# A change to a kernel

A Trainium2 kernel in Tile. Each change is traced through the code before it is run; then its result is given, and at the end why.

## The inputs

From the reference program:

~~~python
D_MODEL = 1024
BATCH = 1
SEQ = 2048
DEPTH = 1
DEC_BATCH = 1
DEC_SEQ = 32
PAST_LEN = 1024
CHUNK = 64
GDN_HEAD_DIM = 128
GDN_WIDTH = D_MODEL // 2
GDN_HEADS = GDN_WIDTH // GDN_HEAD_DIM
GDN_CONV = 4
QKV_COLS = 3 * GDN_WIDTH
S5_WIDTH = D_MODEL // 4
S5_GROUP = 16
S5_GROUPS = S5_WIDTH // S5_GROUP
S5_STATE = 64
CC_WIDTH = D_MODEL - GDN_WIDTH - S5_WIDTH
CC_KERNEL = 31
FFN_HIDDEN = -(-8 * D_MODEL // (3 * 256)) * 256
PLE_DIM = 256
OFF_Z = QKV_COLS
OFF_BA = OFF_Z + GDN_WIDTH
OFF_S5 = OFF_BA + 2 * GDN_HEADS
OFF_CC = OFF_S5 + S5_WIDTH
IN_COLS = OFF_CC + 2 * CC_WIDTH
kernel_name = 'hybrid_streaming_gdn_s5_conformer_step'
F32 = jnp.float32
_first_inputs = setup_inputs
_narrow_inputs = setup_inputs
~~~

## The kernel

This version passes the check below. Parts that the changes do not touch are left out, as marked.

~~~python
import math
from contextlib import ExitStack, contextmanager
import concourse.bass as bass
import concourse.tile as tile
from concourse import mybir
from concourse._compat import with_exitstack
F32 = mybir.dt.float32
F32R = mybir.dt.float32r
AF = mybir.ActivationFunctionType
ALU = mybir.AluOpType
AX = mybir.AxisListType
PSUM = bass.MemoryType.PSUM
DRAM = bass.MemoryType.DRAM
P = 128
TS = 32
BLK = 512
KD = 8
HID = 22
NH = 4
L5 = 8
TAPS = 31
NG = 4
HX = 8
WB = 3
TWO_PI = 2.0 * math.pi
MAGIC = 12582912.0
def chunks_of(n):
    c = -(-n // 512)
    w = n // c
    return [(i * w, w) for i in range(c)]
def pieces(c0, cn, hist):
    out = []
    a, b = c0, min(c0 + cn, BLK)
    if a < b:
        out.append((0, hist + a, b - a))
    a, b = max(c0, BLK), c0 + cn
    if a < b:
        out.append((a - c0, hist + BLK + hist + (a - BLK), b - a))
    return out
class Ctx:
    pass
def rsqrt_cols(G, pool, v, shape, tag):
# ... lines 43 to 47 left out
    y = pool.tile([P, fl], F32, tag=tag + "y", name="rsy")[:n]
    t = pool.tile([P, fl], F32, tag=tag + "t", name="rst")[:n]
    o = pool.tile([P, fl], F32, tag=tag + "o", name="rso")[:n]
# ... lines 51 to 54 left out
    return o
def split_scaled(G, hi, lo, src, g):
    nc = G.nc
    nc.scalar.activation(hi, src, AF.Copy, scale=g)
    nc.vector.scalar_tensor_tensor(lo, src, g, hi.bitcast(F32), op0=ALU.mult, op1=ALU.subtract)
def load_weight(G, src, K, name):
    nc = G.nc
    shp = [P] + (list(K) if isinstance(K, tuple) else [K]) + [P]
    with G.first():
        wr = G.wraw.tile(shp, F32, tag="wr", name=f"wr_{name}")
        nc.sync.dma_start(wr, src)
        wh = G.whi.tile(shp, F32R, tag="wh", name=f"wh_{name}")
        wl = G.wlo.tile(shp, F32R, tag="wl", name=f"wl_{name}")
        nc.scalar.activation(wh, wr, AF.Copy)
        nc.gpsimd.tensor_tensor(wl, wr, wh.bitcast(F32), op=ALU.subtract)
    return wh, wl
def dense(G, pool, tag, w, xh, xl, ks, c0, cn, start=True, stop=True, ps=None):
    nc = G.nc
    wh, wl = w
    if ps is None:
        ps = pool.tile([P, 512], F32, tag=tag, name="ps_d")
    K = len(ks)
    with G.later():
        _dense(nc, ps, wh, wl, xh, xl, ks, K, c0, cn, start, stop)
    return ps
def _dense(nc, ps, wh, wl, xh, xl, ks, K, c0, cn, start, stop):
    for p_, (a, x) in enumerate(((wh, xh), (wh, xl), (wl, xh))):
        for i, k in enumerate(ks):
            nc.tensor.matmul(ps[:, :cn], a[:, i, :], x(k)[:, c0:c0 + cn],
                             start=start and p_ == 0 and i == 0, stop=stop and p_ == 2 and i == K - 1)
def bcast_cols(G, pool, tag, cols, n, dst):
    nc = G.nc
    nw = n // P
    for w0 in range(0, nw, 4):
        m = min(4, nw - w0)
        ps = pool.tile([P, 512], F32, tag=tag, name="ps_bc")
# ... lines 91 to 93 left out
    if n % P:
        ps = pool.tile([P, 512], F32, tag=tag, name="ps_bc")
        nc.tensor.transpose(ps[:, :P], cols[:, nw:nw + 1].to_broadcast([P, P]), G.ident)
        nc.scalar.activation(dst[:, nw * P:n], ps[:, P - n % P:P], AF.Copy)
def rms_bcast(G, pool, pspool, tag, ssum, n, dst):
    nc = G.nc
    nw = -(-n // P)
    tl = n % P
    ps = pspool.tile([P, 512], F32, tag=tag, name="ps_ss")
# ... lines 103 to 106 left out
    v = pool.tile([P, 16], F32, tag="rms_v", name="rms_v")
    nc.vector.tensor_scalar(v[:, :nw], ps[:, :nw], 1.0 / (KD * P), 1e-6, op0=ALU.mult, op1=ALU.add)
    if tl:
        nc.tensor.matmul(ps[:tl, 32:33], ssum[:, n - tl:n], G.ones[:, :1], start=True, stop=True)
        vt = pool.tile([P, 1], F32, tag="rms_vt", name="rms_vt")
# ... lines 112 to 116 left out
def cmul(nc, tmp, ore, oim, are, aim, bre, bim, eng=None):
    e = eng or nc.vector
    t0, t1, t2, t3 = tmp
    e.tensor_tensor(t0, are, bre, op=ALU.mult)
    e.tensor_tensor(t1, aim, bim, op=ALU.mult)
    e.tensor_tensor(t2, are, bim, op=ALU.mult)
    e.tensor_tensor(t3, aim, bre, op=ALU.mult)
    e.tensor_tensor(ore, t0, t1, op=ALU.subtract)
    e.tensor_tensor(oim, t2, t3, op=ALU.add)
def exp_cols(G, pool, out, x, n, w, tag, em1=None):
    V = G.nc.vector
    def t(nm, dt=F32):
        return pool.tile([P, w], dt, tag=tag + nm, name="ex" + nm)[:n]
# ... lines 130 to 132 left out
    V.tensor_scalar(k, k, 127.0, None, op0=ALU.min)
# ... lines 134 to 141 left out
    V.scalar_tensor_tensor(p, p, 1.0, r, op0=ALU.add, op1=ALU.mult)
# ... lines 143 to 147 left out
        V.tensor_scalar(q, e, 1.0, None, op0=ALU.subtract)
        V.tensor_tensor(em1, p, e, op=ALU.mult)
        V.tensor_tensor(em1, em1, q, op=ALU.add)
    V.scalar_tensor_tensor(out, p, 1.0, e, op0=ALU.add, op1=ALU.mult)
def s5_init(G, A, tp, pspool):
    nc = G.nc
    V = nc.vector
    C = Ctx()
    cp = tp
    def t8(name, w=8):
        return tp.tile([P, w], F32, tag=name, name=name)
    def ld(ap, shape, name, pool=tp):
        t = pool.tile(shape, F32, tag=name, name=name)
        nc.sync.dma_start(t, ap)
        return t
# ... lines 163 to 176 left out
    V.tensor_tensor(th, lim, dt, op=ALU.mult)
# ... lines 178 to 180 left out
    E = ee[:, :8]
# ... lines 182 to 184 left out
    V.tensor_scalar(k, k, MAGIC, None, op0=ALU.subtract)
# ... lines 186 to 193 left out
    V.tensor_scalar(y, r, 0.5, None, op0=ALU.mult)
    y2 = t8("y2")
    V.tensor_tensor(y2, y, y, op=ALU.mult)
    def horner(coef, name):
        p = t8(name)
        V.tensor_scalar(p, y2, coef[-1], None, op0=ALU.mult)
        for c in reversed(coef[:-1]):
            V.scalar_tensor_tensor(p, p, c, y2, op0=ALU.add, op1=ALU.mult)
        return p
# ... lines 203 to 205 left out
    V.scalar_tensor_tensor(s, ps_, 1.0, y, op0=ALU.add, op1=ALU.mult)
    c = t8("c")
    V.tensor_scalar(c, pc_, 1.0, None, op0=ALU.add)
    ure = t8("ure")
    uim = t8("uim")
    V.scalar_tensor_tensor(uim, s, 2.0, c, op0=ALU.mult, op1=ALU.mult)
    V.tensor_tensor(ure, s, s, op=ALU.mult)
    V.tensor_scalar(ure, ure, -2.0, 1.0, op0=ALU.mult, op1=ALU.add)
    Lre = tp.tile([P, 9, 8], F32, tag="Lre", name="Lre")
    Lim = tp.tile([P, 9, 8], F32, tag="Lim", name="Lim")
# ... lines 216 to 219 left out
    q = [tp.tile([P, 32], F32, tag=f"q{i}", name=f"q{i}") for i in range(4)]
# ... lines 221 to 228 left out
    V.tensor_tensor(s2, s, s, op=ALU.mult)
# ... lines 230 to 233 left out
    V.tensor_tensor(den, lre, lre, op=ALU.mult)
    V.tensor_tensor(t, lim, lim, op=ALU.mult)
    V.tensor_tensor(den, den, t, op=ALU.add)
# ... lines 237 to 243 left out
    V.tensor_tensor(kre, kre, inv, op=ALU.mult)
    V.tensor_tensor(kim, kim, inv, op=ALU.mult)
    big = [tp.tile([P, 8, 144], F32, tag=f"big{i}", name=f"big{i}") for i in range(4)]
    sh = [P, 8, 16]
    Bre = tp.tile(sh, F32, tag="Bre", name="Bre")
    Bim = tp.tile(sh, F32, tag="Bim", name="Bim")
    bc = lambda x: x[:, :, None].to_broadcast(sh)
    cmul(nc, [x[:, :, :16] for x in big], Bre, Bim, bre0, bim0, bc(kre), bc(kim))
    C.Hre = cp.tile([P, 8, 9, 16], F32, tag="Hre", name="Hre")
    C.nHim = cp.tile([P, 8, 9, 16], F32, tag="nHim", name="nHim")
    Pre = tp.tile([P, 8, 8, 16], F32, tag="Pre", name="Pre")
    Pim = tp.tile([P, 8, 8, 16], F32, tag="Pim", name="Pim")
# ... lines 256 to 263 left out
    for nm, src in (("PTre", Pre), ("PTim", Pim)):
        d = cp.tile([P, 8, P], F32, tag=nm, name=nm)
        for j0 in (0, 4):
            pt = pspool.tile([P, 512], F32, tag="pm", name="ps_pt")
# ... lines 268 to 271 left out
    kg = tp.tile([16, 16, 8, 16], F32, tag="kg", name="kg")
    kgv = kg.rearrange("p (j h) l c -> p j h l c", h=2)
    for j0 in (0, 4):
        for h in range(2):
            hs = slice(h * 64, h * 64 + 64)
            pt = pspool.tile([P, 512], F32, tag="pm", name="ps_kg")
# ... lines 278 to 282 left out
    dd = tp.tile([16, 16, 16], F32, tag="dd", name="dd")
    V.tensor_tensor(dd, G.ident[:16, None, :16].to_broadcast([16, 16, 16]), d16[:, :, None].to_broadcast([16, 16, 16]), op=ALU.mult)
    V.tensor_tensor(kg[:, :, 0], kg[:, :, 0], dd, op=ALU.add)
    C.Toep = cp.tile([P, 16, P], F32, tag="Toep", name="Toep")
# ... lines 287 to 289 left out
    NC = G.UB * BLK // L5
    W = NC + TS // L5
    C.fre = cp.tile([P, 8, W], F32, tag="fre", name="fre")
    C.fim = cp.tile([P, 8, W], F32, tag="fim", name="fim")
# ... lines 294 to 311 left out
    V.tensor_tensor(a, a, b, op=ALU.add)
# ... lines 313 to 317 left out
    C.rho = G.cp.tile([P, 8], F32, tag="rho_c", name="rho_c")
    V.tensor_copy(C.rho, rho)
    C.rt = {}
    for w in (NC, W):
        t = cp.tile([P, 8, w], F32, tag=f"big{2 + (w == W)}", name=f"rt{w}")
# ... lines 323 to 327 left out
    for nm, src in (("PTre", C.PT[0]), ("PTim", C.PT[1]), ("Gre", C.Hre[:, :, 1:9]), ("Gim", C.nHim[:, :, 1:9]), ("Toep", C.Toep),
                    ("fre", C.fre), ("fim", C.fim), (f"rt{NC}", C.rt[NC]), (f"rt{W}", C.rt[W])):
        shp = list(src.shape) if len(src.shape) == 3 else [P, 8, P]
        d = G.dd.tile(shp, F32, tag="s5" + nm, name="s5" + nm)
        G.s5c[nm] = d
        nc.sync.dma_start(d if len(src.shape) == 3 else d.rearrange("p j (l c) -> p j l c", c=16), src)
    G.rho = C.rho
def s5_unit(G, A, u, wp, pspool):
    nc = G.nc
    V = nc.vector
    last = u == G.NU - 1
    NC = G.UB * BLK // L5
    NCT = NC + (TS // L5 if last else 0)
# ... lines 341 to 343 left out
    S1 = None if last else G.kp.tile([P, 8, 2], F32, tag="s5x", name="s5x")
    fin = [wp.tile([P, 8, 2], F32, tag=f"fin{i}", name=f"fin{i}") for i in range(2)] if last else None
    gq = wp.tile([P, 2, n], F32, tag="gq", name="gq")
    glu_w = wp.tile([P, 2, 256], F32, tag="glu", name="glu")
    nc.sync.dma_start(glu_w, A.glu_w)
    for jq in range(4):
        js = slice(jq * 2, jq * 2 + 2)
        def ld(nm, shape, src, tag=None):
            t = wp.tile(shape, F32, tag="c_" + (tag or nm), name="c_" + nm)
            nc.sync.dma_start(t, src)
            return t
        ug = wp.tile([P, 4, NCT], F32, tag="ug", name="ug")
        for l in range(L5):
            nc.sync.dma_start(ug[l * 16:(l + 1) * 16], us[7 - l][jq * 64:(jq + 1) * 64].rearrange("(g ch) c -> ch g c", ch=16))
        PT = [ld(x, [P, 2, P], G.s5c[x][:, js]) for x in ("PTre", "PTim")]
# ... lines 359 to 362 left out
        w = [wp.tile([P, 2, NCT], F32, tag=f"w{i}", name=f"w{i}") for i in range(2)]
        tm = [wp.tile([P, 2, NCT], F32, tag=f"tm{i}", name=f"tm{i}") for i in range(4)]
        for j0 in (0,):
            pv = []
            for ri in range(2):
                p_ = pspool.tile([P, 512], F32, tag="pm", name="ps_v")
# ... lines 369 to 380 left out
        X = [wp.tile([P, 2, NC + 1], F32, tag=f"X{i}", name=f"X{i}") for i in range(2)]
        XD = [wp.tile([P, 2, TS // L5 + 1], F32, tag=f"XD{i}", name=f"XD{i}") for i in range(2)] if last else None
        sc = []
        for i in range(2):
            starts = [(X, 0, X0)] + ([(XD, NC, G.st5)] if last else [])
            for XX, c, x0 in starts:
# ... lines 387 to 390 left out
                c4 = wp.tile([P, 2], F32, tag="c4", name="c4")
# ... lines 392 to 397 left out
        V.tensor_tensor(tm[0], sc[0], fre, op=ALU.mult)
        nc.gpsimd.tensor_tensor(tm[1], sc[1], fim, op=ALU.mult)
        V.tensor_tensor(tm[2], sc[1], fre, op=ALU.mult)
# ... lines 401 to 409 left out
        ys = wp.tile([P, 4, NCT], F32, tag="ys", name="ys")
        ysv = ys.rearrange("p (j h) c -> p j h c", h=2)
        for j0 in (0,):
            for h in range(2):
                hs = slice(h * 64, h * 64 + 64)
                p_ = pspool.tile([P, 512], F32, tag="pm", name="ps_y")
# ... lines 416 to 425 left out
        if jq % 2 == 0:
            yd = G.dp.tile([L5, P, NCT], F32, tag="yd", name="yd")
# ... lines 428 to 432 left out
        yf = wp.tile([P, n], F32, tag="yf", name="yf")
        nc.sync.dma_start(yf.rearrange("p (s c) -> p s c", s=L5), yd.rearrange("s p c -> p s c"))
        t = wp.tile([P, n], F32, tag="gu", name="gu")
# ... lines 436 to 438 left out
        nc.scalar.activation(t, t, AF.Tanh, scale=math.sqrt(2.0 / math.pi))
        nc.scalar.activation(yf, yf, AF.Copy, scale=0.25)
        V.scalar_tensor_tensor(gq[:, jh], t, 1.0, yf, op0=ALU.add, op1=ALU.mult)
    spc = 512 // NCT
    for j in range(2):
        yb = wp.tile([P, n], F32, tag="yf", name="yb")
        for s0 in range(0, L5, spc):
            s1 = min(s0 + spc, L5)
            c0, cn = s0 * NCT, (s1 - s0) * NCT
            p_ = pspool.tile([P, 512], F32, tag="pm", name="ps_glu")
            for k in range(2):
                nc.tensor.matmul(p_[:, :cn], glu_w[:, k, j * P:(j + 1) * P], gq[:, k, c0:c0 + cn], start=k == 0, stop=k == 1)
            t = wp.tile([P, 512], F32, tag="gu2", name="gu2")
# ... lines 452 to 461 left out
    G.s5x = S1
class PhaseA:
    def __init__(self, G, A, ctx):
        self.G, self.A = G, A
        nc = G.nc
        V = nc.vector
        E = lambda name, bufs=1, **k: ctx.enter_context(G.tc.tile_pool(name=name, bufs=bufs, side="left", reuse_waits="tile", **k))
# ... lines 469 to 471 left out
        def const(nm, shp, src):
            t = cp.tile(shp, F32, tag=nm, name=nm)
            nc.sync.dma_start(t, src)
            return t
        self.gm = const("gmix", [P, KD], A.norm_mix)
        self.cw = const("cw", [P, 12, 4], A.conv_w)
        V.tensor_scalar(self.cw, self.cw, 0.5, None, op0=ALU.mult)
        self.tails = cp.tile([P, 12, 3], F32, tag="tails", name="tails")
        nc.gpsimd.memset(self.tails, 0.0)
        self.taild = const("taild", [P, 12, 3], A.st_gconv)
    def conv(self, m, jj, b, hf, hl, bc, n, last, t0):
        G, A, wp = self.G, self.A, self.wp
        nc = G.nc
        V = nc.vector
        tails, taild, cw = self.tails, self.taild, self.cw
        w = load_weight(G, A.w_in[m], KD, "qkv")
        W = BLK + (3 + TS if last else 0)
        raw = wp.tile([P, W + 3], F32, tag="raw", name="raw")
# ... lines 490 to 499 left out
        acc = wp.tile([P, W], F32, tag="gacc", name="gacc")
# ... lines 501 to 503 left out
        th = wp.tile([P, W], F32, tag="gth", name="gth", bufs=1)
        nc.scalar.activation(th, acc, AF.Tanh)
        V.scalar_tensor_tensor(acc, th, 1.0, acc, op0=ALU.add, op1=ALU.mult)
# ... lines 507 to 509 left out
    def block(self, b):
        G, A, wp = self.G, self.A, self.wp
        nc = G.nc
        V = nc.vector
# ... lines 514 to 518 left out
        ssum = wp.tile([P, n], F32, tag="ssum", name="ssum", bufs=1)
        for k in ks:
            xk = wp.tile([P, n], F32, tag="xk", name="xk", bufs=4)
            nc.sync.dma_start(xk, A.xT[:, k, t0:t0 + n])
            a = self.xp.tile([P, n], F32R, tag="ah", name="hh")
            c = self.xp.tile([P, n], F32R, tag="al", name="hl")
# ... lines 525 to 529 left out
            else:
                sq = wp.tile([P, n], F32, tag="sq", name="sq", bufs=1)
                nc.scalar.activation(sq, xk, AF.Square)
                nc.gpsimd.tensor_tensor(ssum, ssum, sq, op=ALU.add)
        bc = wp.tile([P, n], F32, tag="bc", name="bc", bufs=1)
# ... lines 535 to 538 left out
        fb = wp.tile([8, n], F32, tag="gacc", name="fb")
# ... lines 540 to 542 left out
        pb = G.psN.tile([P, 512], F32, tag="pn", name="ps_ba")
        for w in range(4):
            nc.tensor.transpose(pb[:, w * 8:(w + 1) * 8], fb[:, w * P:(w + 1) * P], G.ident[:8, :8])
        ba = wp.tile([P, 4, 8], F32, tag="ba", name="ba")
        V.tensor_tensor(ba, pb[:, :32].rearrange("p (w c) -> p w c", c=8), rc[:, :4, None].to_broadcast([P, 4, 8]), op=ALU.mult)
        gates(G, A, wp, G.psN, ba, b * 4, [P, 4, 8], "gp", G.tp_)
        if last:
            nc.tensor.transpose(pb[:TS, 64:72], fb[:, BLK:n], G.ident[:8, :8])
            bad = wp.tile([TS, 1, 8], F32, tag="bad", name="bad", bufs=1)
            V.tensor_scalar(bad[:, 0], pb[:TS, 64:72], rt, None, op0=ALU.mult)
            gates(G, A, wp, G.psN, bad, 0, [TS, 1, 8], "gd", G.td_)
        for j in range(2):
            w = load_weight(G, A.w_in[16 + j], KD, "u5")
            u = wp.tile([P, L5, n // L5], F32, tag="gacc", name="u5")
# ... lines 557 to 562 left out
        for j in range(2):
            wg = load_weight(G, A.w_in[20 + j], KD, "ccg")
            wa = load_weight(G, A.w_in[18 + j], KD, "cca")
            xc = wp.tile([P, n], F32, tag="raw", name="xc")
            for c0, cn in chunks_of(n):
                cs = slice(c0, c0 + cn)
                pg = dense(G, G.psD, "pd", wg, hf, hl_, ks, c0, cn)
                th = wp.tile([P, n], F32, tag="gacc", name="cgth")[:, cs]
# ... lines 571 to 583 left out
        for h in range(NH):
            w = load_weight(G, A.w_in[12 + h], KD, "z")
            zz = wp.tile([P, n], F32, tag="gacc", name="zz")
# ... lines 587 to 590 left out
            th = wp.tile([P, n], F32, tag="gth", name="zth", bufs=1)
# ... lines 592 to 597 left out
def gates(G, A, wp, pspool, ba, w0, shp, tag, T):
    nc = G.nc
    V = nc.vector
    nt, nw = shp[0], shp[1]
    sh = [nt, nw, 4]
    N = nw * 4
    def tl(name):
        return wp.tile([P, nw, 4], F32, tag=tag + name, name=name)[:nt]
# ... lines 606 to 609 left out
    xs = tl("g_xs")
    V.tensor_tensor(xs, ba[:, :, 4:8], G.dtb[:nt, None, :].to_broadcast(sh), op=ALU.add)
    ex = tl("g_ex")
    nc.scalar.activation(ex, xs, AF.Abs)
# ... lines 614 to 617 left out
    V.tensor_scalar(z, ex, 2.0, None, op0=ALU.add)
    V.reciprocal(z, z)
    V.tensor_tensor(z, z, ex, op=ALU.mult)
    z2 = tl("g_z2")
    V.tensor_tensor(z2, z, z, op=ALU.mult)
# ... lines 623 to 626 left out
    V.scalar_tensor_tensor(p, p, 1.0, z, op0=ALU.add, op1=ALU.mult)
    V.tensor_scalar(xs, xs, 0.0, None, op0=ALU.max)
    V.scalar_tensor_tensor(xs, p, 2.0, xs, op0=ALU.mult, op1=ALU.add)
    g = tl("g_g")
    V.tensor_tensor(g, xs, G.nea[:nt, None, :].to_broadcast(sh), op=ALU.mult)
    g2 = g.rearrange("p w h -> p (w h)")
    ps = pspool.tile([P, 512], F32, tag="pn", name="ps_gc")
    nc.tensor.matmul(ps[:nt, 0:N], G.triu[:nt, :nt], g2, start=True, stop=True)
    nc.tensor.matmul(ps[:, 128:128 + N], G.ones[:nt, :], g2, start=True, stop=True)
    V.tensor_copy(f(T.gc), ps[:nt, 0:N])
    V.tensor_scalar(f(T.ngc), ps[:nt, 0:N], -1.0, None, op0=ALU.mult)
# ... lines 638 to 642 left out
def conformer_block(G, A, b, wp, pspool):
    nc = G.nc
    V = nc.vector
# ... lines 646 to 648 left out
    W = BLK + (30 + TS if last else 0)
    xc = wp.tile([P, 2, W + 30], F32, tag="xc", name="xc")
# ... lines 651 to 660 left out
    acc = wp.tile([P, 2, W], F32, tag="cacc", name="cacc")
# ... lines 662 to 666 left out
    nw = len(offs)
    tk = wp.tile([P, 5, 256], F32, tag="ctk", name="ctk")
    mv = wp.tile([P, 5, 2], F32, tag="cmv", name="cmv")
    for w, o in enumerate(offs):
        p_ = pspool.tile([P, 512], F32, tag="pm", name="ps_ct")
        for j in range(2):
            nc.tensor.transpose(p_[:, j * P:(j + 1) * P], acc[:, j, o:o + P], G.ident)
        nc.scalar.activation(tk[:, w], p_[:, :256], AF.Copy)
        st = wp.tile([P, 6], F32, tag="cst", name="cst")
        V.bn_stats(st, tk[:, w])
        V.bn_aggr(mv[:, w], st)
    ve = wp.tile([P, 5], F32, tag="cve", name="cve")
    V.tensor_scalar(ve[:, :nw], mv[:, :nw, 1], 1e-5, None, op0=ALU.add)
    rs = rsqrt_cols(G, wp, ve[:, :nw], [P, nw], "cln")
    nm = wp.tile([P, 5], F32, tag="cnm", name="cnm")
    V.scalar_tensor_tensor(nm[:, :nw], mv[:, :nw, 0], -1.0, rs, op0=ALU.mult, op1=ALU.mult)
    pj = [pspool.tile([P, 512], F32, tag="pm", name=f"ps_cf{j}") for j in range(2)]
    pd = pspool.tile([P, 512], F32, tag="pm", name="ps_cfd") if last else None
    for w, o in enumerate(offs):
        nc.gpsimd.tensor_scalar(tk[:, w], tk[:, w], rs[:, w:w + 1], nm[:, w:w + 1], op0=ALU.mult, op1=ALU.add)
        for j in range(2):
            d = pj[j][:, w * P:(w + 1) * P] if w < 4 else pd[:, j * P:(j + 1) * P]
            nc.tensor.transpose(d, tk[:, w, j * P:(j + 1) * P], G.ident)
    for j in range(2):
        xn = wp.tile([P, n], F32, tag="cxn", name="cxn")
        nc.scalar.activation(xn[:, :BLK], pj[j], AF.Identity, scale=cn_.g[:, j:j + 1], bias=cn_.bb[:, j:j + 1])
        if last:
            nc.scalar.activation(xn[:, BLK:], pd[:, (j + 1) * P - TS:(j + 1) * P], AF.Identity, scale=cn_.g[:, j:j + 1], bias=cn_.bb[:, j:j + 1])
        th = wp.tile([P, n], F32, tag="cth", name="cth")
        nc.scalar.activation(th, xn, AF.Tanh)
        V.scalar_tensor_tensor(xn, th, 1.0, xn, op0=ALU.add, op1=ALU.mult)
        nc.sync.dma_start(G.mixT[b][:, 6 + j], xn)
def gdn_group(G, sp, pspool, T, tw, nt, nw, S, b, c_out):
    nc = G.nc
    V = nc.vector
# ... lines 702 to 704 left out
    kq = sp.tile([P, 8, nn], F32, tag="kq", name="kq", bufs=1)
    nc.sync.dma_start(kq, G.sild[b][:, 0:8, c_out:c_out + nn])
    vf = sp.tile([P, NH, nn], F32, tag="vf", name="vf", bufs=1)
    nc.sync.dma_start(vf, G.sild[b][:, 8:12, c_out:c_out + nn])
    pn_ = pspool.tile([P, 512], F32, tag="pm", name="ps_nrm")
    ss3 = pn_[:nt, :nw * 8].rearrange("p (w c) -> p w c", c=8)
    for j0 in (0, 4):
        sq = sp.tile([P, 4, nn], F32, tag="U", name="ksq", bufs=1)
        nc.scalar.activation(sq, kq[:, j0:j0 + 4], AF.Square)
        for j in range(4):
            for w in range(nw):
                nc.tensor.matmul(ss3[:, w, j0 + j:j0 + j + 1], sq[:, j, w * nt:(w + 1) * nt], G.ones[:, :1], start=True, stop=True)
    se = sp.tile([P, nw, NH, 2], F32, tag="se", name="se", bufs=1)[:nt]
    V.tensor_scalar(se, ss3.rearrange("p w (h x) -> p w h x", x=2), 1e-6, None, op0=ALU.add)
    rs = rsqrt_cols(G, sp, se.rearrange("p w h x -> p (w h x)"), [nt, nw * 8], "nr").rearrange("p (w h x) -> p w h x", w=nw, x=2)
    ri = sp.tile([P, nw, NH], F32, tag="ri", name="ri")[:nt]
    V.tensor_tensor(ri, se[:, :, :, 0], rs[:, :, :, 0], op=ALU.mult)
    rq = sp.tile([P, nw, NH], F32, tag="rq", name="rq")[:nt]
    V.tensor_scalar(rq, rs[:, :, :, 1], P ** -0.5, None, op0=ALU.mult)
    br2 = sp.tile([P, nw, NH], F32, tag="br", name="br2")[:nt]
    V.reciprocal(br2, se[:, :, :, 0])
    V.tensor_tensor(br2, br2, T.beta[:nt, tw:tw + nw], op=ALU.mult)
    vt = sp.tile([P, nw, NH, P], F32, tag="vt", name="vt", bufs=1)[:nt]
    for w in range(nw):
        pv = pspool.tile([P, 512], F32, tag="pm", name="ps_vt")
        for h in range(NH):
            nc.tensor.transpose(pv[:nt, h * P:(h + 1) * P], vf[:, h, w * nt:(w + 1) * nt], G.ident)
        V.tensor_tensor(vt[:, w], pv[:nt].rearrange("p (h d) -> p h d", h=NH), ri[:, w, :, None].to_broadcast([nt, NH, P]), op=ALU.mult)
    U = sp.tile([P, nh, nt], F32, tag="U", name="U", bufs=1)[:nt]
    AQ = sp.tile([P, nh, nt], F32, tag="AQ", name="AQ", bufs=1)[:nt]
    X = sp.tile([P, nh, nt], F32, tag="X", name="X", bufs=1)[:nt]
    XT = sp.tile([P, nh, nt], F32, tag="XT", name="XT", bufs=1)[:nt]
    nc.gpsimd.memset(X, 0.0)
    nc.gpsimd.memset(XT, 0.0)
    for w in range(nw):
        cw = slice(w * nt, (w + 1) * nt)
        gb = pspool.tile([P, 512], F32, tag="pm", name="ps_gb")
        gb3 = gb[:, :NH * nt].rearrange("p (h c) -> p h c", h=NH)
        for h in range(NH):
            nc.tensor.transpose(gb3[:, h], T.gc[:nt, tw + w, h:h + 1].to_broadcast([nt, P]), G.ident[:nt, :nt])
        Dt = sp.tile([P, NH, nt], F32, tag="t1", name="Dt")[:nt]
        for h in range(NH):
            V.scalar_tensor_tensor(Dt[:, h], gb3[:nt, h], T.ngc[:nt, tw + w, h:h + 1], G.mneg[:nt, :nt], op0=ALU.add, op1=ALU.add)
        nc.scalar.activation(Dt, Dt, AF.Exp)
        eg = sp.tile([P, NH, nt], F32, tag="t3", name="eg", bufs=1)
        nc.scalar.activation(eg, gb3, AF.Exp)
        Ds = sp.tile([P, NH, nt], F32, tag="t2", name="Ds")[:nt]
        nc.gpsimd.tensor_tensor(Ds, Dt, G.strict[:nt, None, :nt].to_broadcast([nt, NH, nt]), op=ALU.mult)
        for h0 in (0, 2):
            kk = pspool.tile([P, 512], F32, tag="pm", name="ps_kk")
            kk4 = kk[:nt, :4 * nt].rearrange("p (h x c) -> p h x c", h=2, x=2)
            for h in (h0, h0 + 1):
                nc.tensor.matmul(kk4[:, h - h0], kq[:, 2 * h, cw], kq[:, 2 * h:2 * h + 2, cw], start=True, stop=True)
            for h in (h0, h0 + 1):
                V.scalar_tensor_tensor(U[:, w * NH + h], kk4[:, h - h0, 0], br2[:nt, w, h:h + 1], Ds[:, h], op0=ALU.mult, op1=ALU.mult)
# ... lines 760 to 762 left out
    ud = G.dp.tile([nr, nh, 16, 16], F32, tag="ud", name="ud")
    for i in range(nr):
        s = slice(i * 16, (i + 1) * 16)
        nc.sync.dma_start(ud[i].rearrange("w r c -> r w c"), U[s, :, s])
    np_ = nr * nh
    cu = sp.tile([P, 16, 16], F32, tag="cu", name="cu", bufs=1)[:np_]
    nc.sync.dma_start(cu, ud.rearrange("i w r c -> (i w) r c"))
    cx = sp.tile([P, 16, 16], F32, tag="cx", name="cx", bufs=1)[:np_]
    nc.gpsimd.tensor_copy(cx, G.eye16[:np_])
    ct = sp.tile([P, 64], F32, tag="ct", name="ct", bufs=1)
    for j in range(15):
        sh = [np_, j + 1, 15 - j]
        t = ct[:np_, :(j + 1) * (15 - j)].rearrange("p (r c) -> p r c", r=j + 1)
        V.tensor_tensor(t, cx[:, 0:j + 1, j:j + 1].to_broadcast(sh), cu[:, j:j + 1, j + 1:].to_broadcast(sh), op=ALU.mult)
        V.tensor_tensor(cx[:, 0:j + 1, j + 1:], cx[:, 0:j + 1, j + 1:], t, op=ALU.subtract)
    cxt = sp.tile([P, 16, 16], F32, tag="cxt", name="cxt", bufs=1)[:np_]
    nc.gpsimd.tensor_copy(cxt, cx.rearrange("p r c -> p c r"))
    for nm, src, dst in (("xd", cx, X), ("xtd", cxt, XT)):
        d = G.dp.tile([nr, nh, 16, 16], F32, tag=nm, name=nm)
        nc.sync.dma_start(d.rearrange("i w r c -> (i w) r c"), src)
        for i in range(nr):
            s = slice(i * 16, (i + 1) * 16)
            nc.sync.dma_start(dst[s, :, s], d[i].rearrange("w r c -> r w c"))
    hb = 16
    while hb < nt:
        for w in range(nw):
            hs = [w * NH + h for h in range(NH)]
            hw = slice(w * NH, (w + 1) * NH)
            big = hb == 64
            a = slice(0, 64) if big else slice(0, nt)
            bb = slice(64, 128) if big else slice(0, nt)
            na = 64 if big else nt
            pq = pspool.tile([P, 512], F32, tag="pm", name="ps_q")
            pq3 = pq[:, :NH * na].rearrange("p (h c) -> p h c", h=NH)
            for h in range(NH):
                nc.tensor.matmul(pq3[bb, h], U[a, hs[h], bb], XT[a, hs[h], a], start=True, stop=True)
            q = sp.tile([P, NH, nt], F32, tag="t1", name="Q")
            nc.scalar.activation(q[bb, :, a], pq3[bb], AF.Copy, scale=-1.0)
            pz = pspool.tile([P, 512], F32, tag="pm", name="ps_z")
            pz3 = pz[:, :NH * na].rearrange("p (h c) -> p h c", h=NH)
            for h in range(NH):
                nc.tensor.matmul(pz3[a, h], q[bb, h, a], X[bb, hs[h], bb], start=True, stop=True)
            if big:
                V.tensor_copy(X[a, hw, bb], pz3[a])
            else:
                for i, o in enumerate(range(0, nt, 2 * hb)):
                    e = nc.scalar if i % 2 else V
                    if i % 2:
                        nc.scalar.activation(X[o:o + hb, hw, o + hb:o + 2 * hb], pz3[o:o + hb, :, o + hb:o + 2 * hb], AF.Copy)
                    else:
                        V.tensor_copy(X[o:o + hb, hw, o + hb:o + 2 * hb], pz3[o:o + hb, :, o + hb:o + 2 * hb])
            if 2 * hb < nt:
                m = slice(0, 64) if hb == 32 else slice(0, nt)
                mn = m.stop
                px = pspool.tile([P, 512], F32, tag="pm", name="ps_x")
                px3 = px[:mn, :NH * mn].rearrange("p (h c) -> p h c", h=NH)
                for h in range(NH):
                    nc.tensor.transpose(px3[:, h], X[m, hs[h], m], G.ident[m, m])
                nc.scalar.activation(XT[m, hw, m], px3, AF.Copy)
        hb *= 2
    o_ = sp.tile([P, nw, NH, P], F32, tag="vf", name="o", bufs=1)[:nt]
    for w in range(nw):
        cw = slice(w * nt, (w + 1) * nt)
        pk = pspool.tile([P, 512], F32, tag="pm", name="ps_ks")
        pk3 = pk[:nt].rearrange("p (h d) -> p h d", h=NH)
        for h in range(NH):
            nc.tensor.matmul(pk3[:, h], kq[:, 2 * h, cw], S[:, h], start=True, stop=True)
        R = sp.tile([P, NH, P], F32, tag="t3", name="R", bufs=1)[:nt]
        for h in range(NH):
            V.scalar_tensor_tensor(R[:, h], pk3[:, h], T.negegc[:nt, tw + w, h:h + 1], vt[:, w, h], op0=ALU.mult, op1=ALU.add)
        py = pspool.tile([P, 512], F32, tag="pm", name="ps_vn")
        py3 = py[:nt].rearrange("p (h d) -> p h d", h=NH)
        for h in range(NH):
            nc.tensor.matmul(py3[:, h], X[:, w * NH + h], R[:, h], start=True, stop=True)
        vn = sp.tile([P, NH, P], F32, tag="t2", name="vn")[:nt]
        V.tensor_tensor(vn, py3, br2[:nt, w, :, None].to_broadcast([nt, NH, P]), op=ALU.mult)
        kt = pspool.tile([P, 512], F32, tag="pm", name="ps_kt")
        for h in range(NH):
            nc.tensor.transpose(kt[:nt, h * P:(h + 1) * P], kq[:, 2 * h, cw], G.ident)
        kd = sp.tile([P, NH, P], F32, tag="kd", name="kd", bufs=1)[:nt]
        V.tensor_tensor(kd, kt[:nt].rearrange("p (h d) -> p h d", h=NH), T.ekd[:nt, tw + w, :, None].to_broadcast([nt, NH, P]), op=ALU.mult)
        pn = pspool.tile([P, 512], F32, tag="pm", name="ps_s")
        pn3 = pn.rearrange("p (h d) -> p h d", h=NH)
        for h in range(NH):
            nc.tensor.matmul(pn3[:, h], kd[:, h], vn[:, h], start=True, stop=True)
        S2 = G.kp.tile([P, NH, P], F32, tag="S", name="S")
        for h in range(NH):
            V.scalar_tensor_tensor(S2[:, h], S[:, h], T.egl[:, tw + w, h:h + 1], pn3[:, h], op0=ALU.mult, op1=ALU.add)
        po = pspool.tile([P, 512], F32, tag="pm", name="ps_o")
        po3 = po[:nt].rearrange("p (h d) -> p h d", h=NH)
        for h in range(NH):
            nc.tensor.matmul(po3[:, h], kq[:, 2 * h + 1, cw], S[:, h], start=True, stop=False)
            nc.tensor.matmul(po3[:, h], AQ[:, w * NH + h], vn[:, h], start=False, stop=True)
        nc.scalar.activation(o_[:, w], po3, AF.Copy)
        S = S2
    sq = sp.tile([P, nw, NH, P], F32, tag="U", name="osq", bufs=1)[:nt]
    nc.scalar.activation(sq, o_, AF.Square)
    ms = sp.tile([P, nw, NH], F32, tag="oms", name="oms")[:nt]
    V.tensor_reduce(ms, sq, axis=AX.X, op=ALU.add)
    r2 = sp.tile([P, nw, NH], F32, tag="or2", name="or2")[:nt]
    V.tensor_tensor(r2, rq, rq, op=ALU.mult)
# ... lines 864 to 867 left out
    for w in range(nw):
        V.tensor_tensor(o_[:, w], o_[:, w], r2[:, w, :, None].to_broadcast([nt, NH, P]), op=ALU.mult)
        zt = sp.tile([P, NH, nt], F32, tag="zt", name="zt", bufs=1)
        nc.sync.dma_start(zt, G.zgd[b][:, :, c_out + w * nt:c_out + (w + 1) * nt])
        pt = pspool.tile([P, 512], F32, tag="pm", name="ps_ot")
        pt3 = pt[:, :NH * nt].rearrange("p (h c) -> p h c", h=NH)
        for h in range(NH):
            nc.tensor.transpose(pt3[:, h], o_[:, w, h], G.ident[:nt, :nt])
        ya = sp.tile([P, NH, nt], F32, tag="ya", name="ya", bufs=1)
        V.scalar_tensor_tensor(ya, pt3, G.gnw[:, 0:1], zt, op0=ALU.mult, op1=ALU.mult)
        nc.sync.dma_start(G.mixT[b][:, 0:4, c_out + w * nt:c_out + (w + 1) * nt], ya)
    return S
class PhaseF:
    def __init__(self, G, A, ctx):
        self.G, self.A = G, A
        nc = G.nc
        E = lambda name, bufs=1, **k: ctx.enter_context(G.tc.tile_pool(name=name, bufs=bufs, side="left", reuse_waits="tile", **k))
        cp = E("fc")
        self.bp = E("fb", KD)
        self.ap = E("fa", NG + 2)
        self.wp = E("fw", 2)
        self.g2 = cp.tile([P, KD], F32, tag="g2", name="g2")
        nc.sync.dma_start(self.g2, A.norm_ffn)
        self.g3 = cp.tile([P, KD], F32, tag="g3", name="g3")
        nc.sync.dma_start(self.g3, A.norm_final)
    def split(self, dh, dl, src, odd):
        nc = self.G.nc
        nc.scalar.activation(dh, src, AF.Copy)
        e = nc.gpsimd if odd else nc.vector
        e.tensor_tensor(dl, src, dh.bitcast(F32), op=ALU.subtract)
    def block(self, b):
        G, A, wp, bp, ap_ = self.G, self.A, self.wp, self.bp, self.ap
        nc = G.nc
        V = nc.vector
# ... lines 902 to 905 left out
        def acts():
            return [bp.tile([P, n], F32R, tag="ah", name="fah") for _ in ks], [bp.tile([P, n], F32R, tag="al", name="fal") for _ in ks]
        hb = []
        ah, al = acts()
        for k in range(KD):
            h = bp.tile([P, n], F32, tag="hb", name="hb", bufs=KD + HX)
            nc.sync.dma_start(h, G.mixT[b][:, k])
            self.split(ah[k], al[k], h, k % 2)
            nc.sync.dma_start(h, A.xT[:, k, t0:t0 + n])
            hb.append(h)
        ssum = wp.tile([P, n], F32, tag="ssum", name="ssum2", bufs=1)
        def squares(m):
            if m == 0:
                nc.scalar.activation(ssum, hb[m], AF.Square)
            else:
                sq = wp.tile([P, n], F32, tag="t0", name="sq2")
                nc.scalar.activation(sq, hb[m], AF.Square)
                V.tensor_tensor(ssum, ssum, sq, op=ALU.add)
        for m in range(KD):
            w = load_weight(G, A.w_out[m], KD, "out")
            for c0, cn in ch:
                p_ = dense(G, G.psD, "pd", w, lambda k: ah[k], lambda k: al[k], ks, c0, cn)
                V.tensor_tensor(hb[m][:, c0:c0 + cn], hb[m][:, c0:c0 + cn], p_[:, :cn], op=ALU.add)
            squares(m)
        bc = wp.tile([P, n], F32, tag="bc", name="bc2", bufs=1)
        rms_bcast(G, wp, G.psN, "pn", ssum, n, bc)
        fh, fl = acts()
        for k in range(KD):
            split_scaled(G, fh[k], fl[k], hb[k], self.g2[:, k:k + 1])
        for g0 in range(0, HID, NG):
            gr = list(range(g0, min(g0 + NG, HID)))
            act = {}
            for j in gr:
                w1 = load_weight(G, A.w1[j], KD, "w1")
                w3 = load_weight(G, A.w3[j], KD, "w3")
                fa = ap_.tile([P, n], F32R, tag="acth", name="acth")
                fb = ap_.tile([P, n], F32R, tag="actl", name="actl")
                act[j] = (fa, fb)
                for c0, cn in ch:
                    cs = slice(c0, c0 + cn)
                    p1 = dense(G, G.psD, "pd", w1, lambda k: fh[k], lambda k: fl[k], ks, c0, cn)
                    a = wp.tile([P, 512], F32, tag="t0", name="fa")[:, :cn]
                    V.tensor_tensor(a, p1[:, :cn], bc[:, cs], op=ALU.mult)
                    th = wp.tile([P, 512], F32, tag="t1", name="fth")[:, :cn]
                    nc.scalar.activation(th, a, AF.Tanh, scale=0.5)
                    V.scalar_tensor_tensor(a, th, 1.0, a, op0=ALU.add, op1=ALU.mult)
                    p3 = dense(G, G.psD, "pd", w3, lambda k: fh[k], lambda k: fl[k], ks, c0, cn)
                    V.scalar_tensor_tensor(th, p3[:, :cn], 0.5, bc[:, cs], op0=ALU.mult, op1=ALU.mult)
                    V.tensor_tensor(a, a, th, op=ALU.mult)
                    nc.scalar.activation(fa[:, cs], a, AF.Copy)
                    V.tensor_tensor(fb[:, cs], a, fa[:, cs].bitcast(F32), op=ALU.subtract)
            for m in range(KD):
# ... lines 958 to 960 left out
                for c0, cn in ch:
                    p_ = dense(G, G.psD, "pd", w, lambda k: act[k][0], lambda k: act[k][1], gr, c0, cn)
                    V.tensor_tensor(hb[m][:, c0:c0 + cn], hb[m][:, c0:c0 + cn], p_[:, :cn], op=ALU.add)
        ah, al = acts()
        for k in range(KD):
            self.split(ah[k], al[k], hb[k], k % 2)
        ph = []
        for k in range(2):
            mx = wp.tile([P, n], F32, tag="t1", name="px")
            nc.sync.dma_start(mx, A.pT[:, k, t0:t0 + n])
            x = ap_.tile([P, n], F32R, tag="acth", name="peh")
            y = ap_.tile([P, n], F32R, tag="actl", name="pel")
            self.split(x, y, mx, k % 2)
            ph.append((x, y))
        ssum = wp.tile([P, n], F32, tag="ssum", name="ssum3", bufs=1)
        for m in range(KD):
# ... lines 977 to 980 left out
            for c0, cn in ch:
                cs = slice(c0, c0 + cn)
                pe = dense(G, G.psD, "pd", wpe, lambda k: ph[k][0], lambda k: ph[k][1], [0, 1], c0, cn)
                pg = dense(G, G.psD, "pd", wg, lambda k: ah[k], lambda k: al[k], ks, c0, cn)
                th = wp.tile([P, 512], F32, tag="t1", name="gth2")[:, :cn]
                nc.scalar.activation(th, pg[:, :cn], AF.Tanh, scale=0.5)
                V.scalar_tensor_tensor(th, th, 1.0, pe[:, :cn], op0=ALU.add, op1=ALU.mult)
                V.scalar_tensor_tensor(hb[m][:, cs], th, 0.5, hb[m][:, cs], op0=ALU.mult, op1=ALU.add)
            squares(m)
        bc = wp.tile([P, n], F32, tag="bc", name="bc3", bufs=1)
        rms_bcast(G, wp, G.psN, "pn", ssum, n, bc)
        for k in range(KD):
            V.scalar_tensor_tensor(hb[k], hb[k], self.g3[:, k:k + 1], bc, op0=ALU.mult, op1=ALU.mult)
            nc.sync.dma_start(A.yT[:, k, t0:t0 + n], hb[k])
@with_exitstack
def trunk_kernel(ctx: ExitStack, tc: tile.TileContext, A):
    nc = tc.nc
    G = Ctx()
    G.tc, G.nc = tc, nc
    PB = 1000000
    G.pr = {"first": 2 * PB, "heads": 3 * PB, "later": 4 * PB}
    @contextmanager
    def at(which):
        old = getattr(G, "cur", None)
        if old is not None:
            G.pr[old] = tc.cur_priority
        G.cur = which
        tc.cur_priority = G.pr[which]
        yield
        G.pr[which] = tc.cur_priority
        G.cur = old
        if old is not None:
            tc.cur_priority = G.pr[old]
    G.first = lambda: at("first")
    G.heads = lambda: at("heads")
    G.later = lambda: at("later")
    ctx.enter_context(at("first"))
    G.T = A.xT.shape[2]
    G.NB = (G.T - TS) // BLK
    NB = G.NB
    E = lambda name, bufs=1, **k: ctx.enter_context(tc.tile_pool(name=name, bufs=bufs, **k))
    G.ns = [BLK + (TS if b == NB - 1 else 0) for b in range(NB)]
    G.dp = E("dram", 2, space=DRAM)
    G.dd = dd = E("dram1", 1, space=DRAM)
    G.mixT = [dd.tile([P, KD, n], F32, tag=f"mixT{b}", name=f"mixT{b}") for b, n in enumerate(G.ns)]
    G.sild = [dd.tile([P, 12, n], F32, tag=f"sild{b}", name=f"sild{b}") for b, n in enumerate(G.ns)]
    G.zgd = [dd.tile([P, NH, n], F32, tag=f"zgd{b}", name=f"zgd{b}") for b, n in enumerate(G.ns)]
    G.xcd = [dd.tile([P, 2, 30 + n], F32, tag=f"xcd{b}", name=f"xcd{b}") for b, n in enumerate(G.ns)]
    G.UB = 2 if NB % 2 == 0 else 1
    G.NU = NB // G.UB
    G.us = [dd.tile([L5, 256, sum(G.ns[u * G.UB:(u + 1) * G.UB]) // L5], F32, tag=f"us{u}", name=f"us{u}") for u in range(G.NU)]
    G.s5c = {}
    G.s5x = None
    G.cp = cp = E("const")
    G.kp = E("keep", 2)
    G.wraw = E("wraw", WB)
    G.whi = E("whi", WB)
    G.wlo = E("wlo", WB)
    G.psD = E("psd", 3, space=PSUM)
    G.psN = E("psn", 1, space=PSUM)
    G.psM = E("psm", 4, space=PSUM)
    def const(nm, shp, src, half=False):
        t = cp.tile(shp, F32, tag=nm, name=nm)
        nc.sync.dma_start(t, src)
        if half:
            nc.vector.tensor_scalar(t, t, 0.5, None, op0=ALU.mult)
        return t
    G.ident = const("ident", [P, P], A.c_ident)
    G.ones = const("ones", [P, P], A.c_ones)
    G.triu = const("triu", [P, P], A.c_triu)
    G.mneg = const("mneg", [P, P], A.c_mneg)
    G.strict = const("strict", [P, P], A.c_strict)
    G.eye16 = const("eye16", [P, 16, 16], A.c_eye16)
    G.mhalf = cp.tile([P, 1], F32, tag="mhalf", name="mhalf")
    nc.gpsimd.memset(G.mhalf, -0.5)
    G.dtb = const("dtb", [P, NH], A.dt_bias)
    G.nea = const("nea", [P, NH], A.a_log)
    exp_cols(G, cp, G.nea, G.nea, P, NH, "nea")
    nc.vector.tensor_scalar(G.nea, G.nea, -1.0, None, op0=ALU.mult)
    G.gnw = const("gnw", [P, 1], A.gdn_norm, half=True)
    G.glu_b = const("glu_b", [P, 2], A.glu_b, half=True)
    G.st5 = const("st5", [P, 8, 2], A.st_s5)
    G.ccw = Ctx()
    for nm, shp, src in (("w", [P, 2, TAPS], A.cc_w), ("b", [P, 2], A.cc_b), ("g", [P, 2], A.ln_g), ("bb", [P, 2], A.ln_b)):
        setattr(G.ccw, nm, const("cc_" + nm, shp, src, half=nm in ("g", "bb")))
    for nm, n, nt in (("tp_", NB * 4, P), ("td_", 1, TS)):
        T = Ctx()
        for f in ("beta", "gc", "ngc", "negegc", "ekd", "egl"):
            setattr(T, f, cp.tile([P if f == "egl" else nt, n, NH], F32, tag=nm + f, name=nm + f))
        setattr(G, nm, T)
    S = G.kp.tile([P, NH, P], F32, tag="S", name="S0")
    nc.gpsimd.memset(S, 0.0)
    R = lambda name, bufs=1: tc.tile_pool(name=name, bufs=bufs, side="right", reuse_waits="tile")
    def s5(u):
        with R(f"s5_{u}") as wp, G.heads():
            s5_unit(G, A, u, wp, G.psM)
    def heads(b, S):
        with R(f"cc_{b}") as wp, G.heads():
            conformer_block(G, A, b, wp, G.psM)
        with R(f"gd_{b}", 2) as sp, G.heads():
            for i in range(2):
                S = gdn_group(G, sp, G.psM, G.tp_, b * 4 + 2 * i, P, 2, S, b, 256 * i)
            if b == NB - 1:
                nc.sync.dma_start(A.gdn_p, S)
                Sd = G.kp.tile([P, NH, P], F32, tag="S", name="Sd0")
# ... lines 1086 to 1089 left out
    with ExitStack() as cx:
        pa = PhaseA(G, A, cx)
        for b in range(NB):
            pa.block(b)
            if b == 0:
                with R("s5i") as tp, G.heads():
                    s5_init(G, A, tp, G.psM)
                S = heads(0, S)
            if b + 1 == G.UB:
                s5(0)
    for b in range(1, G.UB):
        S = heads(b, S)
    pf = PhaseF(G, A, ctx)
    for b in range(NB):
        pf.block(b)
        nb = b + G.UB
        if nb < NB:
            if nb % G.UB == 0:
                s5(nb // G.UB)
            S = heads(nb, S)
def _layout(np, d):
    f = lambda a: np.ascontiguousarray(np.asarray(a), dtype=np.float32)
    def feat(v, k):
        return np.asarray(v).reshape(k, P).T
    def wt(w):
        K, M = w.shape
        return np.asarray(w).reshape(K // P, P, M // P, P).transpose(2, 1, 0, 3)
    def tok(x):
        return np.asarray(x).T.reshape(-1, P, x.shape[0]).transpose(1, 0, 2)
    def pair(a):
        a = np.asarray(a)
        return np.moveaxis(a.reshape((8, P) + a.shape[2:]), 0, 1)
    def row(v):
        return np.repeat(np.asarray(v)[None, :], P, 0)
# ... lines 1124 to 1170 left out
def _out_shapes(T):
    return {"yT": (P, KD, T), "gdn_p": (P, NH, P), "gconv_p": (P, 12, 3), "s5_p": (P, 8, 2), "conv_p": (P, 2, 30),
            "gdn_s": (P, NH, P), "gconv_s": (P, 12, 3), "s5_s": (P, 8, 2), "conv_s": (P, 2, 30)}
def _unlayout(np, r, TP):
    y = r["yT"].transpose(2, 1, 0).reshape(-1, KD * P)
    def gdn(a):
        return a.transpose(1, 0, 2)[None, None]
    def ch(a):
        return a.transpose(2, 1, 0).reshape(1, 1, a.shape[2], -1)
    def s5(a):
        return a.transpose(1, 0, 2).reshape(1, 1, 16, 64, 2)
    out = (y[None, :TP], y[None, TP:], gdn(r["gdn_p"]), ch(r["gconv_p"]), s5(r["s5_p"]), ch(r["conv_p"]),
           gdn(r["gdn_s"]), ch(r["gconv_s"]), s5(r["s5_s"]), ch(r["conv_s"]))
    return tuple(np.ascontiguousarray(a) for a in out)
def kernel(**inputs):
# ... lines 1186 to 1191 left out
    data = _layout(_np, inputs)
    T = data["xT"].shape[2]
    A = Ctx()
    arrays = {}
    for name, a in data.items():
        arrays[f"in_{name}"] = a
        setattr(A, name, nc.dram_tensor(f"in_{name}", a.shape, _mybir.dt.from_np(a.dtype), kind="ExternalInput").ap())
    outs = _out_shapes(T)
    for name, shape in outs.items():
        setattr(A, name, nc.dram_tensor(f"out_{name}", shape, F32, kind="ExternalOutput").ap())
# ... lines 1202 to 1206 left out
~~~

## The check

Each version is built for the chip and then run in the instruction-level simulator with its race detector on. The run must end, and the outputs must be finite and agree with the reference within bounds. A version can fail by a data race, a semaphore race, a deadlock, NaN or inf, wrong values, a read of memory that it has not written, or a refusal by the build. The simulator fills memory that was never written with NaN and refuses most reads of bytes that still belong to an earlier tile. Tile gives a tile its slot at its first write; tiles of one tag take their slots in the order in which the code first writes them, while other ready work may be reordered; a deadlock over slots is found when the kernel is built.

## Change 1, to the kernel above

~~~diff
--- before.py
+++ after.py
@@ -785,40 +785,49 @@
             nc.sync.dma_start(dst[s, :, s], d[i].rearrange("w r c -> r w c"))
     hb = 16
     while hb < nt:
+        big = hb == 64
+        a = slice(0, 64) if big else slice(0, nt)
+        bb = slice(64, 128) if big else slice(0, nt)
+        nhf = nt // 2
+        def half(t, i):
+            return t.rearrange("p (o x c) -> p o x c", x=2, c=hb)[:, :, i]
+        def heads3(t, rows):
+            return t[:, :NH * nhf].rearrange("p (h c) -> p h c", h=NH)[rows]
+        qs, zs = [], []
         for w in range(nw):
-            hs = [w * NH + h for h in range(NH)]
+            pq = pspool.tile([P, 512], F32, tag="pm", name="ps_q")
+            for h in range(NH):
+                nc.tensor.matmul(heads3(pq, bb)[:, h], U[a, w * NH + h, bb], half(XT[a, w * NH + h], 0), start=True, stop=True)
+            q = sp.tile([P, NH, nt], F32, tag="t1", name="Q")
+            if big:
+                nc.scalar.activation(q[bb, :, a], heads3(pq, bb), AF.Copy, scale=-1.0)
+            else:
+                for h in range(NH):
+                    src = heads3(pq, bb)[:, h].rearrange("p (o c) -> p o c", c=hb)[:, :, None, :].to_broadcast([bb.stop - bb.start, nt // (2 * hb), 2, hb])
+                    nc.scalar.activation(q[bb, h].rearrange("p (o x c) -> p o x c", x=2, c=hb), src, AF.Copy, scale=-1.0)
+            qs.append(q)
+        for w in range(nw):
+            pz = pspool.tile([P, 512], F32, tag="pm", name="ps_z")
+            for h in range(NH):
+                nc.tensor.matmul(heads3(pz, a)[:, h], qs[w][bb, h, a], half(X[bb, w * NH + h], 1), start=True, stop=True)
+            zs.append(pz)
+        for w in range(nw):
             hw = slice(w * NH, (w + 1) * NH)
-            big = hb == 64
-            a = slice(0, 64) if big else slice(0, nt)
-            bb = slice(64, 128) if big else slice(0, nt)
-            na = 64 if big else nt
-            pq = pspool.tile([P, 512], F32, tag="pm", name="ps_q")
-            pq3 = pq[:, :NH * na].rearrange("p (h c) -> p h c", h=NH)
-            for h in range(NH):
-                nc.tensor.matmul(pq3[bb, h], U[a, hs[h], bb], XT[a, hs[h], a], start=True, stop=True)
-            q = sp.tile([P, NH, nt], F32, tag="t1", name="Q")
-            nc.scalar.activation(q[bb, :, a], pq3[bb], AF.Copy, scale=-1.0)
-            pz = pspool.tile([P, 512], F32, tag="pm", name="ps_z")
-            pz3 = pz[:, :NH * na].rearrange("p (h c) -> p h c", h=NH)
-            for h in range(NH):
-                nc.tensor.matmul(pz3[a, h], q[bb, h, a], X[bb, hs[h], bb], start=True, stop=True)
-            if big:
-                V.tensor_copy(X[a, hw, bb], pz3[a])
-            else:
-                for i, o in enumerate(range(0, nt, 2 * hb)):
-                    e = nc.scalar if i % 2 else V
-                    if i % 2:
-                        nc.scalar.activation(X[o:o + hb, hw, o + hb:o + 2 * hb], pz3[o:o + hb, :, o + hb:o + 2 * hb], AF.Copy)
-                    else:
-                        V.tensor_copy(X[o:o + hb, hw, o + hb:o + 2 * hb], pz3[o:o + hb, :, o + hb:o + 2 * hb])
-            if 2 * hb < nt:
-                m = slice(0, 64) if hb == 32 else slice(0, nt)
-                mn = m.stop
+            for i, o in enumerate(range(0, nt, 2 * hb)):
+                dst, src = X[o:o + hb, hw, o + hb:o + 2 * hb], heads3(zs[w], slice(o, o + hb))[:, :, i * hb:(i + 1) * hb]
+                if i % 2:
+                    nc.scalar.activation(dst, src, AF.Copy)
+                else:
+                    V.tensor_copy(dst, src)
+        if 2 * hb < nt:
+            m = slice(0, 64) if hb == 32 else slice(0, nt)
+            mn = m.stop
+            for w in range(nw):
                 px = pspool.tile([P, 512], F32, tag="pm", name="ps_x")
                 px3 = px[:mn, :NH * mn].rearrange("p (h c) -> p h c", h=NH)
                 for h in range(NH):
-                    nc.tensor.transpose(px3[:, h], X[m, hs[h], m], G.ident[m, m])
-                nc.scalar.activation(XT[m, hw, m], px3, AF.Copy)
+                    nc.tensor.transpose(px3[:, h], X[m, w * NH + h, m], G.ident[m, m])
+                nc.scalar.activation(XT[m, w * NH:(w + 1) * NH, m], px3, AF.Copy)
         hb *= 2
     o_ = sp.tile([P, nw, NH, P], F32, tag="vf", name="o", bufs=1)[:nt]
     for w in range(nw):
~~~

### Trace

1. The diff is one hunk in the `while hb < nt` loop of `gdn_group`.
- `big`, `a`, `bb` are hoisted; `nhf = nt // 2`, `half` and `heads3` are new.
- Loop one over `w`: `pq` (tag "pm") gets `nhf` columns per head from `half(XT[a, ...], 0)`; `q` (tag "t1") is filled by one activation (big) or four with a broadcast source.
- Loop two: `pz` ("pm") from `half(X[bb, ...], 1)`, kept in `zs`.
- Loop three: copies into `X` from columns `i*hb:(i+1)*hb` of `zs[w]`.
- Loop four: `px` transposes and the `XT` refresh.

2. Sizes. The prompt calls pass nt=128, nw=2, so hb = 16, 32, 64 and nhf=64. The decode call is in left-out lines; `td_` has nt=32 and one window, which gives hb=16 only, nhf=16. `heads3` covers 4×64 = 256 fp32 columns, 1 KiB, inside one bank.

3. Shape of the moving operand. For hb=16, nt=128: `XT[a, k]` is [128,128]; `half` gives [128, 4, 16], columns 0-15, 32-47, 64-79, 96-111, 64 elements against a [128,64] output. For hb=32: [128, 2, 32]. For hb=64: `XT[0:64, k]` is [64,128], o=1, columns 0-63, the same elements as the old `XT[a, hs[h], a]`; `half(X[64:128,k],1)` is columns 64-127, the old `X[bb, hs[h], bb]`. For nt=32: [32,1,16]. Partitions come from dim 0 and later steps (2·hb, 1) stay within the row, which is what the Trainium skill's "SBUF — State Buffer" requires. Does a 3-D moving operand against a differently grouped output build? The printed `matmul(kk4[:, h - h0], ..., kq[:, 2 * h:2 * h + 2, cw])` has a strided 3-D moving operand with a 3-D output; here the output is 2-D with an equal element count. A strict shape comparison in the builder is not visible, so a refusal stays possible but unshown.

4. First product. `matmul` computes lhsT.T @ rhs, so the old pq = Uᵀ·XT, [nt, nt]. The new pq holds only the left-half columns: compact column o·hb+c equals old column o·2hb+c. With `src` broadcast over x, `q[r, h, o·2hb + x·hb + c] = -pq[r, o·hb+c]`. Left-half columns of `q` equal the old ones; right-half columns now hold a duplicate instead of the old values.

5. Does the duplicate reach `X`? `q` is lhsT of the second matmul, so column m of `q` determines only output partition m of `pz`. The copies read `slice(o, o + hb)` with o = 0, 2hb, ...: for hb=16 partitions 0-15, 32-47, 64-79, 96-111; for hb=32 partitions 0-31, 64-95. These are left-half columns only. Partitions fed by duplicates are finite and never copied. The broadcast also leaves all nt columns of `q[bb, h]` written before `qs[w][bb, h, a]` reads them, so no unwritten or earlier-tile bytes are touched.

6. Second product columns. `half(X[bb,k], 1)` makes compact column i·hb+c equal old column i·2hb+hb+c. With o = i·2hb, the old source `o + hb:o + 2 * hb` maps to `i * hb:(i + 1) * hb`. Trips for hb=16: i=0, rows 0-15, src 0-15, dst 16-31; i=1, rows 32-47, src 16-31, dst 48-63; i=3, rows 96-111, src 48-63, dst 112-127. For hb=64: i=0, rows 0-63, src 0-63, dst `X[0:64, hw, 64:128]`, the old `X[a, hw, bb]`. Decode: rows 0-15, src 0-15, dst 16-31. Source and destination are both [hb, 4, hb], start partitions 0, 32, 64, 96 as before.

7. Stale contents of `X` and `XT`. For hb=32, `XT` was refreshed whole at hb=16 (m = 0:128) and is block diagonal in 32s; `X` likewise. At hb=64 only `XT[0:64, ., 0:64]` is read, refreshed at hb=32 with m = 0:64. Both tiles were `memset` to 0.0 in full, so every selected column is written. The same columns entered the used results in the old code, hence the sums are unchanged.

8. Big case writes. `heads3(pq, bb)` is partitions 64-127, columns 0-255, equal to the old `pq3[bb]` with na=64. The activation writes `q[64:128, :, 0:64]` and the matmul reads exactly `qs[w][bb, h, a]`. All PSUM reads cover only matmul-written regions: for non-big, `pq` partitions 0..nt and columns h·nhf onward.

9. The broadcast activation. The source is a PSUM fp32 access [128, 4, 2, 16] with steps 16, 0, 1; the output [128, 4, 2, 16] in SBUF. That is three free dims on each side; the printed `nc.scalar.activation(sq, o_, AF.Square)` has [nt, nw, NH, P], though contiguous. ScalarE may read PSUM at element alignment per the Trainium skill's "PSUM — Partial Sum Buffer"; on a step of 0 in an activation source the Trainium skill does not say. Only the read repeats; each `q` element is written once.

10. Slots of "t1". The pool is `R(f"gd_{b}", 2)`, two slots, and `qs` holds nw=2 tiles together: q0, q1. Earlier "t1" tiles `Dt` are released by readers that precede the loop (lines 760-762 are left out but precede it). Next-level q0 needs q0 of this level released, which happens after its `pz` matmuls. Two live, two slots: it fits.

11. Slots of "pm", four banks. Write order per level: pq0, pq1, pz0, pz1, then px0, px1 where `2 * hb < nt`. pq0 frees after its activations, which need only a "t1" slot. pz0 frees after copies into `X`, which wait on pz0's own matmuls reading `X`. px0, the fifth tile, needs one earlier tile released; pq0 needs nothing later than itself. Each release depends only on tiles first written earlier, so no cycle forms. Tiles before the loop (`kk`, `gb`, `pv`, `pn_`) have their printed readers ahead of it.

12. Ordering. On each `zs[w]` ScalarE and VectorE alternate reads of one bank, in different quadrants for hb=16 (0, 1, 2, 3) and hb=32 (0, 2); Tile also serialises same-bank pairs of two engines in a tensor. Matmuls into one tile share a row start (0 for pq, 64 for big pz), so no two row tiles write one bank. All matmuls use `start=True, stop=True`, so clearing written-bits harms no accumulation. Windows touch disjoint heads `w * NH + h`, so regrouping by stage changes no data flow; Tile tracks the `X` and `XT` read-write edges. No semaphore is handwritten.

13. No fault certain on any schedule was found. The riskiest new access is `qs[w][bb, h, a]` reading all columns of a reused "t1" slot; the broadcast activation into `q[bb, h].rearrange("p (o x c) -> p o x c", ...)` closes it. The residual risk is a build refusal of the step-0 PSUM source or the 3-D moving operand with a 2-D output. The forecast is a pass.

Verdict before the run: it passes the check (chance of passing: 77 in 100).

### Result

The version passed the check.

## Why change 1 passed

A near version read memory that it had not written, or went out of bounds:

~~~text
RuntimeError: Attempt to read data for sbuf tensor Q_2048 (id: 321) accessed memory that's potentially conflicting with
  - Dt_1926 (line 745, id: 311)
~~~

From that version to this one:

~~~diff
--- before.py
+++ after.py
@@ -800,6 +800,10 @@
                 nc.tensor.matmul(heads3(pq, bb)[:, h], U[a, w * NH + h, bb], half(XT[a, w * NH + h], 0), start=True, stop=True)
             q = sp.tile([P, NH, nt], F32, tag="t1", name="Q")
-            nc.scalar.activation(q[bb].rearrange("p h (o x c) -> p h o x c", x=2, c=hb)[:, :, :, 0],
-                                 heads3(pq, bb).rearrange("p h (o c) -> p h o c", c=hb), AF.Copy, scale=-1.0)
+            if big:
+                nc.scalar.activation(q[bb, :, a], heads3(pq, bb), AF.Copy, scale=-1.0)
+            else:
+                for h in range(NH):
+                    src = heads3(pq, bb)[:, h].rearrange("p (o c) -> p o c", c=hb)[:, :, None, :].to_broadcast([bb.stop - bb.start, nt // (2 * hb), 2, hb])
+                    nc.scalar.activation(q[bb, h].rearrange("p (o x c) -> p o x c", x=2, c=hb), src, AF.Copy, scale=-1.0)
             qs.append(q)
         for w in range(nw):
~~~

The weakest place is the second product, `matmul(heads3(pz, a)[:, h], qs[w][bb, h, a], ...)`. For hb = 16 and 32, `a` and `bb` are `slice(0, nt)`, so the stationary operand covers all 128 columns of `q` per head, while `pq` now supplies only 64. `q` shares the tag "t1" with `Dt`, in a pool of two slots.

The near version wrote `[:, :, :, 0]` only: at hb=16 columns 0-15, 32-47, 64-79, 96-111. The other 64 columns still belonged to `Dt`, as the message says: a read of `Q_2048` conflicting with `Dt_1926`. The message does not name the reader, but that matmul is the only read of `q` in the printed code. The rule is the check's own: most reads of bytes that still belong to an earlier tile are refused, this one among them.

The line that closes it is the broadcast activation into `q[bb, h].rearrange("p (o x c) -> p o x c", x=2, c=hb)`, which fills both halves. The original kernel was protected by `activation(q[bb, :, a], pq3[bb], ...)`, a full-width write. With `big`, write and read are both `[bb, ., a]`.

Values hold because the product is lhsT.T @ rhs (the Trainium skill, "TensorE: Matmul & The Clock Gate"): column m of `q` feeds only partition m of `pz`, and the copies take `slice(o, o + hb)`, the left halves. The step-0 PSUM source on the chip: not run.

The trace in hindsight. Step 5 decided it: the duplicates feed only partitions that are never copied, and the broadcast writes all nt columns before `qs[w][bb, h, a]` reads them. Step 13 named that read as the riskiest, and the near version failed on that tile. The result settles two doubts for the build and the simulator only: the 3-D moving operand with a 2-D output (step 3) and the step-0 PSUM source (step 9). Step 2 inferred the decode sizes from `td_`, the call being left out; steps 10 and 11 rested partly on left-out lines for the release of `Dt` and `kk`.

To carry over. When a change narrows what is written into a tile that shares a pool tag with an earlier tile, compare the written columns with the full access pattern of every reader, including a matmul's stationary operand whose extra output partitions are discarded.
